# A change to a kernel

A Trainium2 kernel in Tile for eight cores. Each change is traced through the code before it is run; then its result is given, and at the end why.

## The inputs

From the reference program:

~~~python
D_MODEL = 1024
BATCH = 1
SEQ = 1024
DEPTH = 1
CHUNK = 64
MEM_LEN = 256
W_A = D_MODEL
CONV_A = 3
W_B = D_MODEL
CONV_B = 31
W_X = D_MODEL
N_HEADS_X = 4
HEAD_DIM_X = W_X // N_HEADS_X
EPS = 1e-6
SPLIT_SIZES = (
    W_A, W_A, W_A, W_A,
    W_B, W_B, W_B,
    W_X, W_X,
    D_MODEL, D_MODEL, D_MODEL,
)
IN_COLS = sum(SPLIT_SIZES)
SPLIT_POINTS = tuple(int(v) for v in np.cumsum(SPLIT_SIZES)[:-1])
kernel_name = "hybrid_shortconv_conformer_memxattn_gated"
_drawn_inputs = setup_float32
def setup_float32(seed: int = 0) -> dict:
    key = jax.random.key(0)
    ks = jax.random.split(key, 20)
    f32 = jnp.float32
    nrm = lambda k, shape: jax.random.normal(k, shape, f32)
    return {
        "x": nrm(ks[0], (BATCH, SEQ, D_MODEL)),
        "mem": nrm(ks[1], (BATCH, MEM_LEN, D_MODEL)),
        "norm_g": 1.0 + 0.02 * nrm(ks[2], (DEPTH, D_MODEL)),
        "w_in": nrm(ks[3], (DEPTH, D_MODEL, IN_COLS)) * D_MODEL ** -0.5,
        "conv_a_w": nrm(ks[4], (DEPTH, CONV_A, W_A)) * CONV_A ** -0.5,
        "w_out_a": nrm(ks[5], (DEPTH, W_A, D_MODEL)) * W_A ** -0.5,
        "conv_b_w": nrm(ks[6], (DEPTH, CONV_B, W_B)) * CONV_B ** -0.5,
        "conv_b_b": 0.02 * nrm(ks[7], (DEPTH, W_B)),
        "ln_b_g": 1.0 + 0.02 * nrm(ks[8], (DEPTH, W_B)),
        "ln_b_b": 0.02 * nrm(ks[9], (DEPTH, W_B)),
        "w_out_b": nrm(ks[10], (DEPTH, W_B, D_MODEL)) * W_B ** -0.5,
        "mem_norm_g": 1.0 + 0.02 * nrm(ks[11], (DEPTH, D_MODEL)),
        "w_kv": nrm(ks[12], (DEPTH, D_MODEL, 2 * W_X)) * D_MODEL ** -0.5,
        "w_out_x": nrm(ks[13], (DEPTH, W_X, D_MODEL)) * W_X ** -0.5,
        "w_o": nrm(ks[14], (DEPTH, D_MODEL, D_MODEL)) * D_MODEL ** -0.5,
        "final_g": 1.0 + 0.02 * nrm(ks[15], (D_MODEL,)),
    }
def setup_float32(seed=0):
    import zlib
    import numpy as np
    out = dict(_drawn_inputs(seed))
    spreads = {}
    factors = {'norm_g': 4.085,
     'conv_b_b': 63.696,
     'ln_b_g': 64.0,
     'ln_b_b': 64.0,
     'mem_norm_g': 34.741,
     'final_g': 8.187}
    for name, (base, spread) in spreads.items():
        noise = np.random.default_rng([zlib.crc32(name.encode()), seed]).standard_normal(out[name].shape)
        drawn = base * np.exp(spread * noise) if base else spread * noise
        out[name] = __import__('jax').numpy.asarray(drawn.astype(out[name].dtype))
    for name, factor in factors.items():
        out[name] = (out[name] * factor).astype(out[name].dtype)
    return out
def setup_inputs():
    return {k: jnp.asarray(v).astype(jnp.bfloat16) for k, v in setup_float32(0).items()}
~~~

## The kernel

This version passes the check below.

~~~python
import numpy as np
from contextlib import ExitStack
import concourse.bass as bass
from concourse import mybir
from concourse.libnrt import (
    PhysicalAddress,
    get_dma_mask_from_physical,
    logical_to_physical_core_id,
)
from concourse.kernels.custom_comms.mesh import (
    tile_mesh_alltoall_device,
)
BF = mybir.dt.bfloat16
FP16 = mybir.dt.float16
F32 = mybir.dt.float32
ACT = mybir.ActivationFunctionType
ALU = mybir.AluOpType
AX = mybir.AxisListType
GROUPS = [list(range(8))]
EPS = 1e-6
ALL = ("core_a", "core_b", "hbm")
C_ID, C_DL, C_PM = 0, 128, 144
C_N = 272
S_N = 8 * 41
def input_shard_spec():
    return {
        "conv_a_w": (None, None, ALL),
        "conv_b_w": (None, None, ALL),
        "conv_b_b": (None, ALL),
    }
def _consts():
    c = np.zeros((128, C_N), np.float32)
    c[:, C_ID : C_ID + 128] = np.eye(128)
    for q in range(128):
        c[q, C_DL + q % 16] = 1.0
        c[q, C_PM + q % 32 : C_PM + 128 : 32] = 1.0 / 1024
    return c
def _shifts():
    c = np.zeros((32, S_N), np.float32)
    for j in range(8):
        for tap in range(31):
            c[tap, j * 41 + 30 - tap + j] = 0.5
        c[31, j * 41 + 40] = 1.0
    return c
def kernel(tc, ins, outs):
    nc = tc.nc
    out = outs[0]
    xrow = ins["x"][0].rearrange("(t p) d -> t p d", p=8)
    w_in = ins["w_in"][0].rearrange("(kb k) n -> k kb n", k=128)
    w_kv = ins["w_kv"][0].rearrange("(kb k) n -> k kb n", k=128)
    consts = nc.inline_tensor(_consts(), name="k_consts")
    shifts = nc.inline_tensor(_shifts(), name="k_shifts")
    with ExitStack() as es:
        cp = es.enter_context(tc.sbuf_pool(name="cp", bufs=1))
        wp = es.enter_context(tc.sbuf_pool(name="wp", bufs=1))
        wk = es.enter_context(tc.sbuf_pool(name="wk", bufs=2))
        dp = es.enter_context(tc.tile_pool(name="dp", bufs=1, space=bass.MemoryType.DRAM))
        pm = es.enter_context(tc.psum_pool(name="pm", bufs=6))
        pt = es.enter_context(tc.psum_pool(name="pt", bufs=2))
        def r2(name, dt=BF, shape=(128, 1024)):
            return cp.tile(list(shape), dt, name=name, tag="r2", bufs=8)
        es.enter_context(tc.manual_schedule())
        def after(late, early):
            tc.add_manual_dep(
                late.ins,
                early.ins.name,
                mybir.DependencyInfo(mybir.DependencyClass.Sync, mybir.DependencyReason.DATA),
                reason="load order",
            )
        pid = nc.sync.partition_id()
        head = pid // 2
        half = nc.vector.partition_id() % 2
        x0 = r2("x0")
        nc.sync.dma_start(out=x0[:], in_=xrow[:, bass.ds(pid, 1), :].rearrange("t o d -> t (o d)"))
        mt = []
        for i in range(2):
            t = r2(f"mt{i}")
            nc.sync.dma_start(out=t[:], in_=ins["mem"][0, i * 128 : (i + 1) * 128, :])
            mt.append(t)
        cst = cp.tile([128, C_N], F32, name="cst")
        gs = cp.tile([16, 128], BF, name="gs")
        nc.scalar.dma_start(out=cst[:], in_=consts[:, :])
        nc.scalar.dma_start(out=gs[0:8, :], in_=ins["norm_g"][0].rearrange("(r c) -> r c", c=128))
        nc.scalar.dma_start(out=gs[8:16, :], in_=ins["mem_norm_g"][0].rearrange("(r c) -> r c", c=128))
        sht = cp.tile([32, S_N], F32, name="sht")
        small = cp.tile([64, 128], BF, name="small")
        wz = cp.tile([32, 8, 8, 128], BF, name="wz", tag="big", bufs=1)
        nc.vector.memset(small[:], 0.0)
        ones_f = cp.tile([128, 128], F32, name="ones_f")
        nc.gpsimd.memset(ones_f[:], 1.0)
        nhalf = cp.tile([128, 1], F32, name="nhalf")
        nc.gpsimd.memset(nhalf[:], -0.5)
        warm = cp.tile([128, 1], F32, name="warm")
        nc.gpsimd.tensor_tensor(warm[:], ones_f[:, 0:1], nhalf[:], ALU.pow)
        nc.gpsimd.dma_start(out=small[0:31, :], in_=ins["conv_b_w"][0])
        nc.gpsimd.dma_start(out=small[31:32, :], in_=ins["conv_b_b"][:, :])
        nc.gpsimd.dma_start(out=small[32:35, :], in_=ins["conv_a_w"][0])
        nc.gpsimd.dma_start(out=small[35:43, :], in_=ins["ln_b_g"][0].rearrange("(r c) -> r c", c=128))
        nc.gpsimd.dma_start(out=small[43:51, :], in_=ins["ln_b_b"][0].rearrange("(r c) -> r c", c=128))
        nc.gpsimd.dma_start(out=sht[:], in_=shifts[:, :])
        def load_sec(sec, name, behind=None):
            t = wp.tile([128, 8, 128], BF, name=name, tag="ws", bufs=6)
            d = nc.sync.dma_start(out=t[:], in_=w_in[:, :, bass.ds(pid * 128 + sec * 1024, 128)])
            if behind is not None:
                after(d, behind)
            return t
        def load4(src, name, behind=None):
            t = wp.tile([128, 8, 256], BF, name=name, tag="w4", bufs=12)
            d = nc.sync.dma_start(out=t[:], in_=src)
            if behind is not None:
                after(d, behind)
            return t
        wkk = load4(w_kv[:, :, bass.ds(head * 256, 256)], "wkk")
        wkv = load4(w_kv[:, :, bass.ds(head * 256 + 1024, 256)], "wkv")
        ones_bf = cp.tile([128, 128], BF, name="ones_bf")
        nc.gpsimd.memset(ones_bf[:], 1.0 / 1024.0)
        xg = cp.tile([128, 8, 132], BF, name="xg")
        nc.gpsimd.memset(xg[:, :, 0:4], 0.0)
        nc.vector.memset(wz[:, 0:4], 0.0)
        ident = cp.tile([128, 128], FP16, name="ident")
        nc.vector.tensor_copy(ident[:], cst[:, C_ID : C_ID + 128])
        identb = cp.tile([128, 128], BF, name="identb")
        nc.vector.tensor_copy(identb[:], cst[:, C_ID : C_ID + 128])
        delta = cp.tile([128, 16], BF, name="delta")
        nc.vector.tensor_copy(delta[:], cst[:, C_DL : C_DL + 16])
        def bank():
            return pm.tile([128, 512], F32, name="ps_m", tag="ps_m")
        ps_g = bank()
        nc.tensor.matmul(ps_g[:, 0:16], lhsT=gs[:, :], rhs=identb[0:16, 0:16], start=True, stop=True)
        gcol = cp.tile([128, 16], F32, name="gcol")
        nc.vector.tensor_copy(gcol[:], ps_g[:, 0:16])
        def sumsq(src):
            junk = wk.tile([128, 1024], BF, name="junk", tag="junk", bufs=2)
            ss = wk.tile([128, 1], F32, name="ss", tag="ss", bufs=4)
            nc.scalar.activation(junk[:], src[:], ACT.Square, accum_out=ss[:])
            v = wk.tile([128, 1], F32, name="rs_v", tag="rs_v", bufs=4)
            nc.vector.tensor_scalar(v[:], ss[:], 1024.0 * EPS, None, ALU.add)
            return v
        def rstd(v):
            r = wk.tile([128, 1], F32, name="rs_r", tag="rs_r", bufs=4)
            nc.gpsimd.tensor_tensor(r[:], v[:], nhalf[:], ALU.pow)
            return r
        def transposed(src, r):
            dg = wk.tile([128, 128], FP16, name="dg", tag="dg", bufs=2)
            nc.vector.tensor_scalar(dg[:], ident[:], r[:], 32.0, ALU.mult, ALU.mult)
            pss = []
            for q in range(2):
                ps = bank()
                for k in range(4):
                    kb = q * 4 + k
                    nc.tensor.matmul(
                        ps[:, k * 128 : (k + 1) * 128],
                        lhsT=src[:, kb * 128 : (kb + 1) * 128],
                        rhs=dg[:],
                        start=True,
                        stop=True,
                    )
                pss.append(ps[:].rearrange("p (k t) -> p k t", k=4))
            return pss
        def gains(c, q, n):
            return gcol[:, c + q * 4 : c + q * 4 + 4].unsqueeze(2).to_broadcast([128, 4, n])
        uT = cp.tile([128, 2, 8, 8, 64], FP16, name="uT")
        memT = cp.tile([128, 8, 256], FP16, name="memT")
        mine = cp.tile([128, 2, 8, 64], FP16, name="mine")
        def put_x(pss, hh):
            for q in range(2):
                last = nc.vector.tensor_tensor(
                    mine[:, hh, q * 4 : q * 4 + 4, :],
                    pss[q][:, :, hh * 64 : (hh + 1) * 64],
                    gains(0, q, 64),
                    ALU.mult,
                )
            return last
        def put_m(pss, i):
            for q in range(2):
                nc.vector.tensor_tensor(
                    memT[:, q * 4 : q * 4 + 4, i * 128 : (i + 1) * 128], pss[q], gains(8, q, 128), ALU.mult
                )
        flat = [uT[:, hh].rearrange("p r k t -> p r (k t)") for hh in range(2)]
        with tc.collective(replica_groups=GROUPS, shared_outs=flat, sems=2) as cc:
            rx = rstd(sumsq(x0))
            px = transposed(x0, rx)
            rm0 = rstd(sumsq(mt[0]))
            put_x(px, 0)
            pm0 = transposed(mt[0], rm0)
            sent = put_x(px, 1)
            incs = []
            for hh in range(2):
                if hh == 1:
                    rm1 = rstd(sumsq(mt[1]))
                incs.append(
                    cc.remote_dma_broadcast_einops(
                        flat[hh],
                        mine[:, hh].rearrange("p k t -> p (k t)"),
                        remote_sem=cc.sems[hh],
                        repeat="R p f -> S p R f",
                    )
                )
            for hh in range(2):
                cc.wait_inc(cc.sems[hh], incs[hh], acquire=[flat[hh]])
        wgate = load_sec(5, "wgate", sent)
        wval = load_sec(4, "wval")
        wq = load4(w_in[:, :, bass.ds(head * 256 + 7 * 1024, 256)], "wq")
        wzb = load_sec(6, "wzb")
        wzx = load4(w_in[:, :, bass.ds(head * 256 + 8 * 1024, 256)], "wzx")
        put_m(pm0, 0)
        pm1 = transposed(mt[1], rm1)
        put_m(pm1, 1)
        shift = cp.tile([32, 8, 41], BF, name="shift")
        nc.vector.tensor_copy(shift[:], sht[:].rearrange("k (j n) -> k j n", j=8))
        nc.scalar.copy(wz[:, 4:8], wz[:, 0:4])
        def urhs(kb, h):
            return uT[:, h, :, kb, :]
        def proj(w, m0, rhs, ps):
            for kb in range(8):
                nc.tensor.matmul(
                    ps, lhsT=w[:, kb, m0 : m0 + 128], rhs=rhs(kb), start=(kb == 0), stop=(kb == 7)
                )
        v3 = "p (r t) -> p r t"
        def sec(w, h):
            ps = bank()
            proj(w, 0, lambda kb: urhs(kb, h), ps[:].rearrange(v3, r=8))
            return ps
        kT = cp.tile([128, 2, 256], FP16, name="kT")
        vm = cp.tile([128, 2, 256], BF, name="vm")
        psk = bank()
        psv = bank()
        for j in range(2):
            proj(wkk, j * 128, lambda kb: memT[:, kb, :], psk[:, j * 256 : (j + 1) * 256])
        nc.vector.tensor_copy(kT[:], psk[:].rearrange("p (j m) -> p j m", j=2))
        for j in range(2):
            for kb in range(8):
                nc.tensor.matmul(
                    psv[:, j * 256 : (j + 1) * 256],
                    lhsT=memT[:, kb, j * 128 : (j + 1) * 128],
                    rhs=wkv[:, kb, :],
                    start=(kb == 0),
                    stop=(kb == 7),
                )
        nc.vector.tensor_copy(vm[:], psv[:].rearrange("p (j m) -> p j m", j=2))
        for j in range(8):
            nc.gpsimd.tensor_copy(
                wz[:, :, j, j * 16 : (j + 1) * 16], small[0:32, :].rearrange("k (g c) -> k g c", g=8)
            )
        ps_s = bank()
        nc.tensor.matmul(ps_s[:, 0:64], lhsT=small[:, :], rhs=identb[0:64, 0:64], start=True, stop=True)
        colw = cp.tile([128, 64], F32, name="colw")
        nc.vector.tensor_copy(colw[:], ps_s[:, 0:64])
        ps_v = bank()
        for g in range(8):
            for j in range(8):
                nc.tensor.matmul(
                    ps_v[:, g * 41 : (g + 1) * 41],
                    lhsT=wz[:, g, j, :],
                    rhs=shift[:, j, :],
                    start=(j == 0),
                    stop=(j == 7),
                )
        vv = cp.tile([128, 8, 41], F32, name="vv")
        nc.vector.tensor_copy(vv[:], ps_v[:, 0:328].rearrange("p (g n) -> p g n", g=8))
        tm = cp.tile([128, 8, 40, 16], BF, name="tm", tag="b10", bufs=2)
        for g in range(8):
            nc.gpsimd.tensor_tensor(
                tm[:, g],
                vv[:, g, 0:40].unsqueeze(2).to_broadcast([128, 40, 16]),
                delta[:].unsqueeze(1).to_broadcast([128, 40, 16]),
                ALU.mult,
            )
        uh = cp.tile([128, 8, 8, 64], FP16, name="uh")
        nc.vector.tensor_copy(
            uh[:].rearrange("p r k t -> p (r k t)"),
            uT[:].rearrange("p h r k t -> p (h r k t)")[:, bass.ds(half * 4096, 4096)],
        )
        yb_in = r2("yb_in", shape=(128, 8, 128))
        for h in range(2):
            psg = sec(wgate, h)
            psv = sec(wval, h)
            tg = wk.tile([128, 512], F32, name="tg", tag="tf", bufs=2)
            nc.scalar.activation(tg[:], psg[:], ACT.Tanh, scale=0.5)
            nc.vector.scalar_tensor_tensor(
                yb_in[:, :, h * 64 : (h + 1) * 64],
                tg[:].rearrange(v3, r=8),
                1.0,
                psv[:].rearrange(v3, r=8),
                ALU.add,
                ALU.mult,
            )
        scr = dp.tile([128, 1024], BF, name="scr")
        nc.sync.dma_start(out=scr[:], in_=yb_in[:].rearrange("p r t -> p (r t)"))
        for j in range(8):
            eng = nc.gpsimd if j in (1, 4, 6) else nc.sync
            eng.dma_start(
                out=xg[j * 16 : (j + 1) * 16, :, 4:132],
                in_=scr[:].rearrange("(g c) (j t) -> j c g t", g=8, j=8)[j],
            )
        wga = load_sec(9, "wga")
        wgb = load_sec(10, "wgb")
        wgx = load_sec(11, "wgx")
        wc = load_sec(1, "wc")
        qT = r2("qT", FP16, (128, 2, 512))
        for j in range(2):
            ps = bank()
            proj(wq, j * 128, lambda kb: uh[:, :, kb, :], ps[:].rearrange(v3, r=8))
            nc.scalar.activation(qT[:, j, :], ps[:], ACT.Copy, scale=1.0 / 16.0)
        sax = cp.tile([128, 8, 5, 128], BF, name="sax", tag="b10", bufs=2)
        for h in range(2):
            ps = sec(wzb, h)
            nc.scalar.activation(sax[:, :, 0, h * 64 : (h + 1) * 64], ps[:].rearrange(v3, r=8), ACT.Silu)
        mx = cp.tile([128, 4], F32, name="mx")
        sm = cp.tile([128, 4], F32, name="sm")
        rc = cp.tile([128, 4], F32, name="rc")
        pr = r2("pr", shape=[128, 4, 256])
        pT = r2("pT", shape=[128, 2, 512])
        for i2 in range(2):
            ps = bank()
            for k in range(2):
                rt = i2 * 2 + k
                for j in range(2):
                    nc.tensor.matmul(
                        ps[:, k * 256 : (k + 1) * 256],
                        lhsT=qT[:, j, rt * 128 : (rt + 1) * 128],
                        rhs=kT[:, j, :],
                        start=(j == 0),
                        stop=(j == 1),
                    )
            nc.vector.tensor_reduce(
                mx[:, i2 * 2 : i2 * 2 + 2], ps[:].rearrange("p (k m) -> p k m", k=2), AX.X, ALU.max, negate=True
            )
            for k in range(2):
                rt = i2 * 2 + k
                nc.scalar.activation(
                    pr[:, rt, :],
                    ps[:, k * 256 : (k + 1) * 256],
                    ACT.Exp,
                    bias=mx[:, rt : rt + 1],
                    accum_out=sm[:, rt : rt + 1],
                )
        nc.vector.reciprocal(rc[:], sm[:])
        for rt in range(4):
            nc.vector.tensor_scalar(pr[:, rt, :], pr[:, rt, :], rc[:, rt : rt + 1], None, ALU.mult)
        yg = r2("yg", shape=[128, 8, 128])
        for gh in range(2):
            ps = bank()
            for gi in range(4):
                g = gh * 4 + gi
                for b in range(5):
                    nc.tensor.matmul(
                        ps[:, gi * 128 : (gi + 1) * 128],
                        lhsT=tm[:, g, b * 8 : (b + 1) * 8, :],
                        rhs=xg[:, g, 4 - b : 132 - b],
                        start=(b == 0),
                        stop=(b == 4),
                    )
            convd = nc.vector.tensor_tensor(
                yg[:, gh * 4 : gh * 4 + 4, :],
                ps[:].rearrange("p (g t) -> p g t", g=4),
                vv[:, gh * 4 : gh * 4 + 4, 40:41].to_broadcast([128, 4, 128]),
                ALU.add,
            )
        wxi = load_sec(2, "wxi", convd)
        wza = load_sec(3, "wza")
        def load_outs(name, behind=None):
            v = ins[name][0].rearrange("(kb k) n -> k kb n", k=128)
            return [load4(v[:, :, c * 256 : (c + 1) * 256], f"{name}{c}", behind) for c in range(4)]
        wox = load_outs("w_out_x")
        wob = load_outs("w_out_b")
        wb = load_sec(0, "wb")
        xo = cp.tile([128, 4, 256], BF, name="xo")
        gf = cp.tile([128, 256], BF, name="gf")
        for e in range(4):
            nc.sync.dma_start(
                out=xo[e * 32 : (e + 1) * 32],
                in_=xrow[:, bass.ds(pid, 1), e * 256 : (e + 1) * 256].rearrange("(g t) o d -> t g (o d)", g=4),
            )
            nc.sync.dma_start(
                out=gf[e * 32 : (e + 1) * 32, :],
                in_=ins["final_g"][e * 256 : (e + 1) * 256].unsqueeze(0).to_broadcast([32, 256]),
            )
        rb = r2("rb", shape=[128, 8, 128])
        tile_mesh_alltoall_device(
            tc, rb[:], yg[:], "R (S c) g t -> S (g c) R t", {"c": 16}, replica_groups=GROUPS
        )
        zx = r2("zx", shape=[128, 2, 512])
        for j in range(2):
            ps = bank()
            proj(wzx, j * 128, lambda kb: uh[:, :, kb, :], ps[:].rearrange(v3, r=8))
            nc.scalar.activation(zx[:, j, :], ps[:], ACT.Silu)
        pst = pt.tile([128, 2, 512], BF, name="ps_p", tag="ps_t")
        for rt in range(4):
            for m in range(2):
                nc.tensor.transpose(
                    pst[:, m, rt * 128 : (rt + 1) * 128], pr[:, rt, m * 128 : (m + 1) * 128], identb[:]
                )
        nc.vector.tensor_copy(pT[:], pst[:])
        for j in range(2):
            ps = bank()
            for m in range(2):
                nc.tensor.matmul(
                    ps[:], lhsT=vm[:, m, j * 128 : (j + 1) * 128], rhs=pT[:, m, :], start=(m == 0), stop=(m == 1)
                )
            nc.vector.tensor_tensor(
                sax[:, :, 4, j * 64 : (j + 1) * 64],
                ps[:].rearrange(v3, r=8),
                zx[:, j, :].rearrange(v3, r=8),
                ALU.mult,
            )
        gated = []
        def gate(i, w, h):
            ps = sec(w, h)
            tg = wk.tile([128, 512], F32, name="tg", tag="tf", bufs=2)
            nc.scalar.activation(tg[:], ps[:], ACT.Tanh, scale=0.5)
            last = nc.vector.tensor_scalar(
                sax[:, :, 1 + i, h * 64 : (h + 1) * 64], tg[:].rearrange(v3, r=8), 0.5, 0.5, ALU.mult, ALU.add
            )
            gated.append(last)
        gate(0, wga, 0)
        ps_mu = bank()
        for r in range(8):
            nc.tensor.matmul(ps_mu[:, 0:128], lhsT=ones_bf[:], rhs=rb[:, r, :], start=(r == 0), stop=(r == 7))
        yc = r2("yc", shape=(128, 8, 128))
        nc.vector.tensor_tensor(
            yc[:], rb[:], ps_mu[:, 0:128].unsqueeze(1).to_broadcast([128, 8, 128]), ALU.subtract
        )
        sq = r2("sq", shape=(128, 8, 128))
        nc.scalar.activation(sq[:], yc[:], ACT.Square)
        gate(0, wga, 1)
        gate(1, wgb, 0)
        ps_va = bank()
        for r in range(8):
            nc.tensor.matmul(ps_va[:, 0:1], lhsT=sq[:, r, :], rhs=ones_bf[:, 0:1], start=(r == 0), stop=(r == 7))
        vr = cp.tile([128, 1], F32, name="vr")
        nc.vector.tensor_scalar(vr[:], ps_va[:, 0:1], EPS, None, ALU.add)
        rs = cp.tile([128, 1], F32, name="rs")
        nc.gpsimd.tensor_tensor(rs[:], vr[:], nhalf[:], ALU.pow)
        dg = cp.tile([128, 128], F32, name="dgf")
        nc.vector.tensor_scalar(dg[:], cst[:, 0:128], rs[:], None, ALU.mult)
        gate(1, wgb, 1)
        ps_r = bank()
        nc.tensor.matmul(ps_r[:, 0:128], lhsT=ones_f[:], rhs=dg[:], start=True, stop=True)
        nc.vector.tensor_tensor(yc[:], yc[:], ps_r[:, 0:128].unsqueeze(1).to_broadcast([128, 8, 128]), ALU.mult)
        gate(2, wgx, 0)
        gate(2, wgx, 1)
        woa = load_outs("w_out_a", gated[-1])
        wo = cp.tile([128, 8, 1024], BF, name="w_o", tag="big", bufs=1)
        for c in range(4):
            nc.sync.dma_start(
                out=wo[:, 2 * c : 2 * c + 2, :],
                in_=ins["w_o"][0].rearrange("(kb k) n -> k kb n", k=128)[:, 2 * c : 2 * c + 2, :],
            )
        rax = cp.tile([128, 8, 5, 128], BF, name="rax")
        tile_mesh_alltoall_device(
            tc,
            rax[:].rearrange("p r a t -> p r (a t)"),
            sax[:].rearrange("p r a t -> p r (a t)"),
            replica_groups=GROUPS,
        )
        ab = r2("ab", shape=(128, 8, 128))
        for r in range(8):
            nc.scalar.activation(
                ab[:, r, :], yc[:, r, :], ACT.Silu, bias=colw[:, 43 + r : 44 + r], scale=colw[:, 35 + r : 36 + r]
            )
        cx = cp.tile([128, 10, 128], BF, name="cx")
        za = r2("za", shape=(128, 2, 512))
        nc.vector.memset(cx[:, 0:2, 0:1], 0.0)
        for h in range(2):
            ps1 = sec(wc, h)
            ps2 = sec(wxi, h)
            ct = wk.tile([128, 512], BF, name="ct", tag="ct", bufs=2)
            nc.scalar.copy(ct[:], ps1[:])
            nc.vector.tensor_tensor(
                cx[:, 2:10, h * 64 : (h + 1) * 64],
                ct[:].rearrange(v3, r=8),
                ps2[:].rearrange(v3, r=8),
                ALU.mult,
            )
        nc.vector.tensor_copy(cx[:, 0:2, 1:128], cx[:, 8:10, 0:127])
        ca = cp.tile([128, 8, 128], F32, name="ca")
        nc.vector.tensor_scalar(ca[:], cx[:, 2:10, :], colw[:, 34:35], None, ALU.mult)
        nc.vector.scalar_tensor_tensor(ca[:], cx[:, 1:9, :], colw[:, 33:34], ca[:], ALU.mult, ALU.add)
        nc.vector.scalar_tensor_tensor(ca[:], cx[:, 0:8, :], colw[:, 32:33], ca[:], ALU.mult, ALU.add)
        for h in range(2):
            ps = sec(wza, h)
            nc.scalar.activation(za[:, h, :], ps[:], ACT.Silu)
        sa = r2("sa", shape=(128, 8, 128))
        for h in range(2):
            ps = sec(wb, h)
            hs = slice(h * 64, (h + 1) * 64)
            ba = wk.tile([128, 512], BF, name="ba", tag="ct", bufs=2)
            nc.vector.tensor_tensor(
                ba[:].rearrange(v3, r=8), ca[:, :, hs], ps[:].rearrange(v3, r=8), ALU.mult
            )
            nc.vector.tensor_tensor(
                sa[:, :, hs], ba[:].rearrange(v3, r=8), za[:, h, :].rearrange(v3, r=8), ALU.mult
            )
        ra = r2("ra", shape=(128, 8, 128))
        tile_mesh_alltoall_device(tc, ra[:], sa[:], replica_groups=GROUPS)
        nc.vector.tensor_tensor(ab[:], ab[:], rax[:, :, 0, :], ALU.mult)
        ogt = [cp.tile([128, 2, 8, 256], BF, name=f"og{i}", tag="b10", bufs=2) for i in range(2)]
        og = [ogt[g // 2][:, g % 2] for g in range(4)]
        cc = es.enter_context(
            tc.collective(replica_groups=GROUPS, shared_outs=[t[:, 1:8] for t in og], sems=4, stream="out")
        )
        ov = out[0].rearrange("(t p) d -> t p d", p=8)
        def store(eng, g, e):
            es_ = slice(e * 32, (e + 1) * 32)
            eng.dma_start(out=ov[g * 32 : (g + 1) * 32, :, e * 256 : (e + 1) * 256], in_=og[g][es_])
        def to_root(g):
            recv = cc.sems[g]
            landed = og[g][:, 1:8]
            for arm in tc.SwitchCoreId([mybir.EngineType.Pool, mybir.EngineType.SP]):
                rank = arm.logical % 8
                def phys(r):
                    return logical_to_physical_core_id(arm.logical - rank + r, arm.node_id_4, trn_type="TRN2")
                def mask(r):
                    return get_dma_mask_from_physical(phys(r), phys(0))
                if rank == 0:
                    cc.wait_entry_barrier(synchronizes=[landed])
                    cc.wait_inc(recv, sum(mask(r).bit_count() for r in range(1, 8)), acquire=[landed])
                    for e in range(2):
                        store(nc.sync, g, e)
                else:
                    pa = PhysicalAddress.from_phys(phys(0), node_id=arm.node_id_4)
                    cc.remote_dma(
                        og[g][:, rank, :],
                        og[g][:, 0, :],
                        remote_sem=recv,
                        pid=pa.pnc,
                        routing_id=pa.rid,
                        dma_engine_mask=mask(rank),
                    )
        macc = cp.tile([128, 8, 128], F32, name="macc")
        for bi, w4 in ((2, wox), (1, wob)):
            for q in range(2):
                ps = bank()
                for d in range(4):
                    db = q * 4 + d
                    for k in range(8):
                        nc.tensor.matmul(
                            ps[:, d * 128 : (d + 1) * 128],
                            lhsT=w4[db // 2][:, k, (db % 2) * 128 : (db % 2 + 1) * 128],
                            rhs=ab[:, k, :]
                            if bi == 1
                            else rax[:, k - k % 2 : k - k % 2 + 2, 4, (k % 2) * 64 : (k % 2 + 1) * 64],
                            start=(k == 0),
                            stop=(k == 7),
                        )
                dst = macc[:, q * 4 : q * 4 + 4, :]
                gsl = rax[:, q * 4 : q * 4 + 4, 1 + bi, :]
                psr = ps[:].rearrange("p (d t) -> p d t", d=4)
                if bi == 2:
                    nc.vector.tensor_tensor(dst, gsl, psr, ALU.mult)
                else:
                    tmp = wk.tile([128, 4, 128], F32, name="tmp", tag="tf", bufs=2)
                    nc.vector.tensor_tensor(tmp[:], gsl, psr, ALU.mult)
                    nc.vector.tensor_tensor(dst, dst, tmp[:], ALU.add)
        mT = r2("mT", shape=(128, 8, 128))
        psa = [bank(), bank()]
        def out_a(g, dbs):
            for db in dbs:
                for k in range(8):
                    nc.tensor.matmul(
                        psa[g][:, db * 64 : (db + 1) * 64],
                        lhsT=woa[db // 2][:, k, (db % 2) * 128 : (db % 2 + 1) * 128],
                        rhs=ra[:, k, g * 64 : (g + 1) * 64],
                        start=(k == 0),
                        stop=(k == 7),
                    )
        def merge(g):
            ts = slice(g * 64, (g + 1) * 64)
            tmp = wk.tile([128, 8, 64], F32, name="tmp", tag="tf", bufs=2)
            nc.vector.tensor_tensor(
                tmp[:], rax[:, :, 1, ts], psa[g][:].rearrange("p (d t) -> p d t", d=8), ALU.mult
            )
            nc.vector.tensor_tensor(mT[:, :, ts], macc[:, :, ts], tmp[:], ALU.add)
        pso = {}
        def out_matmul(g, ds):
            if g not in pso:
                pso[g] = bank()
            for d in ds:
                for e in range(4):
                    nc.tensor.matmul(
                        pso[g][e * 32 : (e + 1) * 32, 0:256],
                        lhsT=mT[:, d, g * 32 : (g + 1) * 32],
                        rhs=wo[:, d, e * 256 : (e + 1) * 256],
                        start=(d == 0),
                        stop=(d == 7),
                        tile_position=(0, e * 32),
                    )
        def residual(g):
            hh = wk.tile([128, 256], F32, name="hh", tag="hh", bufs=4)
            nc.vector.tensor_tensor(hh[:], xo[:, g, :], pso[g][:, 0:256], ALU.add)
            junk = wk.tile([128, 256], BF, name="junk2", tag="junk", bufs=2)
            ss = wk.tile([128, 1], F32, name="ss2", tag="ss", bufs=4)
            nc.scalar.activation(junk[:], hh[:], ACT.Square, accum_out=ss[:])
            return hh, ss
        def mean(ss):
            ps_n = bank()
            nc.tensor.matmul(ps_n[:, 0:1], lhsT=cst[:, C_PM : C_PM + 128], rhs=ss[:], start=True, stop=True)
            v = wk.tile([128, 1], F32, name="rs_v2", tag="rs_v", bufs=4)
            nc.vector.tensor_scalar(v[:], ps_n[:, 0:1], EPS, None, ALU.add)
            return rstd(v)
        def finish(g, hh, r):
            nc.vector.scalar_tensor_tensor(og[g][:, 0, :], hh[:], r[:], gf[:], ALU.mult, ALU.mult)
            to_root(g)
        out_a(0, range(8))
        merge(0)
        out_a(1, range(6))
        out_matmul(0, range(8))
        out_a(1, range(6, 8))
        h0, s0 = residual(0)
        merge(1)
        out_matmul(1, range(8))
        h1, s1 = residual(1)
        r0 = mean(s0)
        finish(0, h0, r0)
        out_matmul(2, range(8))
        r1 = mean(s1)
        h2, s2 = residual(2)
        finish(1, h1, r1)
        out_matmul(3, range(8))
        h3, s3 = residual(3)
        r2_ = mean(s2)
        finish(2, h2, r2_)
        r3 = mean(s3)
        finish(3, h3, r3)
        for arm in tc.SwitchCoreId([mybir.EngineType.Activation, mybir.EngineType.SP]):
            if arm.logical % 8 == 0:
                for g in range(4):
                    for e in range(2, 4):
                        store(nc.scalar, g, e)
~~~

## The check

Each version is built for the chip and then run in the instruction-level simulator with its race detector on. The run must end, and the outputs must be finite and agree with the reference within bounds. A version can fail by a data race, a semaphore race, a deadlock, NaN or inf, wrong values, a read of memory that it has not written, or a refusal by the build. The simulator fills memory that was never written with NaN and refuses most reads of bytes that still belong to an earlier tile. Tile gives a tile its slot at its first write; tiles of one tag take their slots in the order in which the code first writes them, while other ready work may be reordered; a deadlock over slots is found when the kernel is built.

## Change 1, to the kernel above

~~~diff
--- before.py
+++ after.py
@@ -70,7 +70,7 @@
         pid = nc.sync.partition_id()
         head = pid // 2
         half = nc.vector.partition_id() % 2
-        x0 = r2("x0")
+        x0 = cp.tile([128, 1024], BF, name="x0")
         nc.sync.dma_start(out=x0[:], in_=xrow[:, bass.ds(pid, 1), :].rearrange("t o d -> t (o d)"))
         mt = []
         for i in range(2):
@@ -159,7 +159,7 @@
             return pss
         def gains(c, q, n):
             return gcol[:, c + q * 4 : c + q * 4 + 4].unsqueeze(2).to_broadcast([128, 4, n])
-        uT = cp.tile([128, 2, 8, 8, 64], FP16, name="uT")
+        uT = cp.tile([128, 2, 8, 8, 64], FP16, name="uT", tag="uT", bufs=1)
         memT = cp.tile([128, 8, 256], FP16, name="memT")
         mine = cp.tile([128, 2, 8, 64], FP16, name="mine")
         def put_x(pss, hh):
@@ -365,13 +365,8 @@
         wox = load_outs("w_out_x")
         wob = load_outs("w_out_b")
         wb = load_sec(0, "wb")
-        xo = cp.tile([128, 4, 256], BF, name="xo")
         gf = cp.tile([128, 256], BF, name="gf")
         for e in range(4):
-            nc.sync.dma_start(
-                out=xo[e * 32 : (e + 1) * 32],
-                in_=xrow[:, bass.ds(pid, 1), e * 256 : (e + 1) * 256].rearrange("(g t) o d -> t g (o d)", g=4),
-            )
             nc.sync.dma_start(
                 out=gf[e * 32 : (e + 1) * 32, :],
                 in_=ins["final_g"][e * 256 : (e + 1) * 256].unsqueeze(0).to_broadcast([32, 256]),
@@ -495,18 +490,16 @@
         ra = r2("ra", shape=(128, 8, 128))
         tile_mesh_alltoall_device(tc, ra[:], sa[:], replica_groups=GROUPS)
         nc.vector.tensor_tensor(ab[:], ab[:], rax[:, :, 0, :], ALU.mult)
-        ogt = [cp.tile([128, 2, 8, 256], BF, name=f"og{i}", tag="b10", bufs=2) for i in range(2)]
-        og = [ogt[g // 2][:, g % 2] for g in range(4)]
+        og = cp.tile([128, 8, 1024], BF, name="og", tag="uT", bufs=1)
+        landed = [og[g * 32 : (g + 1) * 32, 1:8, :] for g in range(4)]
         cc = es.enter_context(
-            tc.collective(replica_groups=GROUPS, shared_outs=[t[:, 1:8] for t in og], sems=4, stream="out")
+            tc.collective(replica_groups=GROUPS, shared_outs=landed, sems=4, stream="out")
         )
         ov = out[0].rearrange("(t p) d -> t p d", p=8)
-        def store(eng, g, e):
-            es_ = slice(e * 32, (e + 1) * 32)
-            eng.dma_start(out=ov[g * 32 : (g + 1) * 32, :, e * 256 : (e + 1) * 256], in_=og[g][es_])
-        def to_root(g):
+        def block(g, r, e):
+            return og[g * 32 : (g + 1) * 32, r, e * 256 : (e + 1) * 256]
+        def to_root(g, src):
             recv = cc.sems[g]
-            landed = og[g][:, 1:8]
             for arm in tc.SwitchCoreId([mybir.EngineType.Pool, mybir.EngineType.SP]):
                 rank = arm.logical % 8
                 def phys(r):
@@ -514,19 +507,27 @@
                 def mask(r):
                     return get_dma_mask_from_physical(phys(r), phys(0))
                 if rank == 0:
-                    cc.wait_entry_barrier(synchronizes=[landed])
-                    cc.wait_inc(recv, sum(mask(r).bit_count() for r in range(1, 8)), acquire=[landed])
-                    for e in range(2):
-                        store(nc.sync, g, e)
+                    cc.wait_entry_barrier(synchronizes=[landed[g]])
+                    cc.wait_inc(recv, sum(mask(r).bit_count() for r in range(1, 8)), acquire=[landed[g]])
+                    nc.sync.dma_start(
+                        out=ov[g * 32 : (g + 1) * 32].rearrange("t p d -> t (p d)"),
+                        in_=og[g * 32 : (g + 1) * 32].rearrange("t p d -> t (p d)"),
+                    )
                 else:
                     pa = PhysicalAddress.from_phys(phys(0), node_id=arm.node_id_4)
-                    cc.remote_dma(
-                        og[g][:, rank, :],
-                        og[g][:, 0, :],
-                        remote_sem=recv,
-                        pid=pa.pnc,
-                        routing_id=pa.rid,
-                        dma_engine_mask=mask(rank),
+                    cc.remote_dma_fused(
+                        [
+                            bass.RemoteDMATransfer(
+                                dma_engine_mask=mask(rank),
+                                pieces=[
+                                    (
+                                        [src[e * 32 : (e + 1) * 32, :]],
+                                        [bass.Dst(block(g, rank, e), rid=pa.rid, pnc=pa.pnc, write_sem=recv.sem)],
+                                    )
+                                    for e in range(4)
+                                ],
+                            )
+                        ]
                     )
         macc = cp.tile([128, 8, 128], F32, name="macc")
         for bi, w4 in ((2, wox), (1, wob)):
@@ -573,58 +574,64 @@
             )
             nc.vector.tensor_tensor(mT[:, :, ts], macc[:, :, ts], tmp[:], ALU.add)
         pso = {}
-        def out_matmul(g, ds):
-            if g not in pso:
-                pso[g] = bank()
-            for d in ds:
+        def out_matmul(g):
+            pso[g] = bank()
+            rows = slice(g * 32, (g + 1) * 32)
+            for d in range(9):
                 for e in range(4):
+                    cols = slice(e * 256, (e + 1) * 256)
                     nc.tensor.matmul(
                         pso[g][e * 32 : (e + 1) * 32, 0:256],
-                        lhsT=mT[:, d, g * 32 : (g + 1) * 32],
-                        rhs=wo[:, d, e * 256 : (e + 1) * 256],
+                        lhsT=identb[:, rows] if d == 0 else mT[:, d - 1, rows],
+                        rhs=x0[:, cols] if d == 0 else wo[:, d - 1, cols],
                         start=(d == 0),
-                        stop=(d == 7),
+                        stop=(d == 8),
                         tile_position=(0, e * 32),
                     )
-        def residual(g):
-            hh = wk.tile([128, 256], F32, name="hh", tag="hh", bufs=4)
-            nc.vector.tensor_tensor(hh[:], xo[:, g, :], pso[g][:, 0:256], ALU.add)
+        def sumsq_out(g):
             junk = wk.tile([128, 256], BF, name="junk2", tag="junk", bufs=2)
             ss = wk.tile([128, 1], F32, name="ss2", tag="ss", bufs=4)
-            nc.scalar.activation(junk[:], hh[:], ACT.Square, accum_out=ss[:])
-            return hh, ss
+            nc.scalar.activation(junk[:], pso[g][:, 0:256], ACT.Square, accum_out=ss[:])
+            return ss
         def mean(ss):
             ps_n = bank()
             nc.tensor.matmul(ps_n[:, 0:1], lhsT=cst[:, C_PM : C_PM + 128], rhs=ss[:], start=True, stop=True)
             v = wk.tile([128, 1], F32, name="rs_v2", tag="rs_v", bufs=4)
             nc.vector.tensor_scalar(v[:], ps_n[:, 0:1], EPS, None, ALU.add)
             return rstd(v)
-        def finish(g, hh, r):
-            nc.vector.scalar_tensor_tensor(og[g][:, 0, :], hh[:], r[:], gf[:], ALU.mult, ALU.mult)
-            to_root(g)
+        def finish(g, r):
+            of = wk.tile([128, 256], BF, name="of", tag="of", bufs=4)
+            nc.vector.scalar_tensor_tensor(of[:], pso[g][:, 0:256], r[:], gf[:], ALU.mult, ALU.mult)
+            return of
+        def own(g, of, eng):
+            for e in range(4):
+                eng(block(g, 0, e), of[e * 32 : (e + 1) * 32, :])
         out_a(0, range(8))
         merge(0)
         out_a(1, range(6))
-        out_matmul(0, range(8))
+        out_matmul(0)
         out_a(1, range(6, 8))
-        h0, s0 = residual(0)
+        s0 = sumsq_out(0)
         merge(1)
-        out_matmul(1, range(8))
-        h1, s1 = residual(1)
+        out_matmul(1)
+        s1 = sumsq_out(1)
         r0 = mean(s0)
-        finish(0, h0, r0)
-        out_matmul(2, range(8))
+        of0 = finish(0, r0)
+        own(0, of0, nc.vector.tensor_copy)
+        to_root(0, of0)
+        out_matmul(2)
+        s2 = sumsq_out(2)
         r1 = mean(s1)
-        h2, s2 = residual(2)
-        finish(1, h1, r1)
-        out_matmul(3, range(8))
-        h3, s3 = residual(3)
+        of1 = finish(1, r1)
+        to_root(1, of1)
+        out_matmul(3)
+        s3 = sumsq_out(3)
+        own(1, of1, nc.scalar.copy)
         r2_ = mean(s2)
-        finish(2, h2, r2_)
+        of2 = finish(2, r2_)
+        to_root(2, of2)
+        own(2, of2, nc.scalar.copy)
         r3 = mean(s3)
-        finish(3, h3, r3)
-        for arm in tc.SwitchCoreId([mybir.EngineType.Activation, mybir.EngineType.SP]):
-            if arm.logical % 8 == 0:
-                for g in range(4):
-                    for e in range(2, 4):
-                        store(nc.scalar, g, e)
+        of3 = finish(3, r3)
+        own(3, of3, nc.vector.tensor_copy)
+        to_root(3, of3)
~~~

### Trace

1. The hunks in order.
 - `x0` leaves tag `r2` (8 slots of 2048 B) for its own cp tile.
 - `uT` gets tag `uT`, bufs=1.
 - `xo` and its four loads go away.
 - `ogt`/`og` (two 8192 B tiles in tag `b10`) become one `og` [128, 8, 1024] in tag `uT`, with `landed[g]` = rows 32g..32g+31, index 1:8.
 - `store` is replaced by `block(g, r, e)`, and `to_root` takes `src`.
 - The root's store is one DMA of all eight indices. The peers use `remote_dma_fused` with four pieces.
 - `out_matmul` gets a ninth step adding `x0` through `identb`. `residual` becomes `sumsq_out`, reading PSUM.
 - `finish` writes `of` (tag `of`, bufs=4). `own` copies it into `block(g, 0, e)`.
 - The tail is reordered, and the final Activation stores go away.

2. Space. `x0` adds 2048 B and the removed `xo` returns 2048 B. `of` is 4 × 512 = 2048 B and the removed `hh` returns 4 × 1024 = 4096 B. `og` is 8·1024·2 = 16384 B and `uT` is 2·8·8·64·2 = 16384 B, so the shared slot does not grow. `b10` still holds `tm` and `sax` at 10240 B each. The total falls.

3. Tag `r2` without `x0`. Does removing one member make another wait in a circle? The sequence becomes mt0, mt1, yb_in, qT, pr, pT, yg, rb in the first eight slots, then zx, yc, sq, ab, za, sa, ra, mT. zx needs a free slot; mt0 and mt1 are finished after `transposed`, long before. yc follows into the other one, and sq can take yb_in's after the `scr` store. Later tiles follow readers that stand earlier in the code. No circle appears.

4. Slot `uT` to `og`. Can `og` be given the slot while `uT` is still read? The last reader of `uT` is `sec(wb, 1)`, through `urhs`; `uh` was copied far earlier. Both stand above `og = cp.tile(...)`. The collective over `landed` and the first `own` come after them. The root passes `wait_entry_barrier(synchronizes=[landed[g]])`, and peers write only through the collective that declares `shared_outs=landed`. The old tile is released by instructions that need nothing from `og`, so the slot wait ends.

5. The new matmul step. For d=0, `lhsT=identb[:, rows]` is [128, 32] and `rhs=x0[:, cols]` is [128, 256], both BF. The product is x0 rows 32g..32g+31, columns 256e..256e+255, written to PSUM partitions 32e..32e+31. That matches the later `mT` steps: first d=1 uses `mT[:, 0]`/`wo[:, 0]`, middle d=4 uses index 3, last d=8 uses index 7 with stop. `start` at d=0 occurs for each e in its own quadrant; the Trainium skill's PSUM page says clearing covers the bank times the quadrants written, so the four groups stay apart. `x0` is not written after its load, so its rows are intact.

6. PSUM slots in the tail, six in `ps_m`. First writes run psa0, psa1, pso0, pso1, ps_n(s0), pso2, then ps_n(s1), pso3, ps_n(s2), ps_n(s3). The seventh needs a free bank: psa0 is done after `merge(0)`. The eighth can use psa1 after `merge(1)`, or ps_n(s0)'s. pso0 lives until `finish(0)`, which precedes `out_matmul(2)`. Even with pso1, pso2 and pso3 held, three banks remain. Is the Activation read of pso against the Vector read in `finish` unordered? `finish` needs `r`, which comes from `ss`, written by that same Activation instruction, so it is ordered.

7. Operands of `finish` and `own`. `scalar_tensor_tensor` has one PSUM tensor input, `pso[g]`, and one SBUF tensor input, `gf`, which is within the one-PSUM-tensor limit. `own` moves 32 rows from partition 32e to partition 32g with a single input, on Vector or Activation, both starting on quadrants. It writes index 0 only, so it does not overlap `landed`, which is 1:8. For `src`, the peer reads `of`, written by `finish` before `to_root`.

8. Increment counts. The root waits for `sum(mask(r).bit_count() ...)`, and each peer issues one transfer with `mask(rank)` and four pieces, each naming `write_sem=recv.sem`. Whether four pieces give one increment per engine or four is not visible in the printed lines, so this stays undecided.

9. The root's store reads `in_=og[g * 32 : (g + 1) * 32].rearrange("t p d -> t (p d)")`: all eight indices, including 0. Who writes index 0 on core 0, and before which store?
 - g=0: `own(0, of0, nc.vector.tensor_copy)` stands before `to_root(0, of0)`, so the dependency holds.
 - g=1: `of1 = finish(1, r1)`, then `to_root(1, of1)`, then `out_matmul(3)`, `sumsq_out(3)`, and only then `own(1, of1, nc.scalar.copy)`.
 - g=2: `to_root(2, of2)`, then `own(2, of2, nc.scalar.copy)`.
 - g=3: `own` comes first.

10. Trip g=1 on core 0. At the store, og[32:64, 0, 0:1024], 2048 B per partition, has been written by no instruction in the code so far. `finish` now writes `of1`, not `og`. `wait_inc(..., acquire=[landed[1]])` covers 1:8 only. The remote pieces from ranks 1 to 7 go to indices 1 to 7. `own(0)` touched rows 0..31. The dependency that Tile derives runs in code order: the later `own(1)` is a write after the store's read, so the copy is made to wait for the store rather than the reverse. No schedule puts the data there first.

11. What stands in those bytes? They are the first 2048 B of the slot, which `uT` filled with FP16 activations from the first broadcast. They are still the earlier tile's bytes under `og`'s name. Such a read is refused. If it were allowed, a block of `out` would come out wrong. Group 2 has the same defect at rows 64..95.

12. Weighing. Space, banks, matmul sums and operand legality close; the increment count stays undecided on the printed lines. Step 10 holds on every schedule: core 0's store for group 1 reads index 0 before its only writer. The forecast is a read of bytes that still hold another tile's data, with wrong values second if it were let through.

Verdict before the run: it reads memory that it has not written, or goes out of bounds (chance of passing: 4 in 100).

### Result

The version read memory that it had not written, or went out of bounds.

~~~text
concourse.bass_interp.WorkerFailure: Worker process crashed during simulation: 1 (exit code 1)
Worker 1 raised RuntimeError: Attempt to read data for sbuf tensor og_861 (id: 111) accessed memory that's potentially conflicting with
- uT_163 (line 162, id: 25)
~~~

## Trying a fix

Step 10 found this fault and step 11 the slot: `og_861` stands where `uT_163` stood, and rank 0 stores index 0 of groups 1 and 2 before `own`. No printed line ties worker 1 to a core. Each copy must precede its `to_root`, as for groups 0 and 3.

~~~diff
--- before.py
+++ after.py
@@ -624,12 +624,12 @@
         r1 = mean(s1)
         of1 = finish(1, r1)
+        own(1, of1, nc.scalar.copy)
         to_root(1, of1)
         out_matmul(3)
         s3 = sumsq_out(3)
-        own(1, of1, nc.scalar.copy)
         r2_ = mean(s2)
         of2 = finish(2, r2_)
+        own(2, of2, nc.scalar.copy)
         to_root(2, of2)
-        own(2, of2, nc.scalar.copy)
         r3 = mean(s3)
         of3 = finish(3, r3)
~~~

All four stores now follow the writes of index 0, and the received indices 1 to 7 are covered by `acquire`. The moved copies need only `of1` and `of2`, so no circle of waits arises, and no space or bank changes. The remaining risk is the one step 8 left open: whether four pieces with `write_sem` raise the count that the root expects, which the first fault may have hidden. Chance of passing: 83 in 100.

The patched version passed the check.

The run confirms the patch with both groups moved; neither move ran alone, and the patched version was not run on a chip. It cures the fault: each root store now stands after the four copies that fill its index 0, and no wait was added beyond that. It gives up a place in Activation's order: the copy for group 1 now stands ahead of `sumsq_out(3)`. No other printed place needs mending.

## Why change 1 failed

Dependencies follow code order, so a read placed before the only local writer is never made to wait for it. The rule that bytes of an earlier tile may not be read comes from the check. Before the change, `finish` wrote `og[g][:, 0, :]` itself, ahead of `to_root(g)`.

A chip would be harmed too: by the code, the store would send old `uT` bytes to `out`, and the later copy would never reach it. Not run.

The trace in hindsight. The forecast was right, by the real cause. Steps 9 to 11 decided it.

False step: step 3 lists tag `r2` in the order of the `tile()` calls and puts `pT` among the first eight. Slots go by first write, and `nc.vector.tensor_copy(pT[:], pst[:])` stands below the loop that writes `zx`. So `zx` takes the eighth slot and `pT` is the first to need a freed one, which `mt0` or `mt1` gives; the conclusion that no circle appears still holds.

Step 8 left the increments of the four fused pieces open. The patched version keeps the same `remote_dma_fused` and `wait_inc` lines, so the simulator accepts that count.

To carry over. When a result is first staged in another tile and copied later, check for each group that the copy stands in the code before every read that is meant to see the copied bytes, above all where the read covers more than the `acquire` range.
